# A change to a kernel

A Trainium2 kernel in raw Bass. Each change is traced through the code before it is run; then its result is given, and at the end why.

## The inputs

From the reference program:

~~~python
D_MODEL = 1024
BATCH = 1
SEQ = 256
DEPTH = 1
D_MIX = D_MODEL
D_CONV = D_MIX // 2
CONV_GROUPS = 8
D_GLA = D_MIX - D_CONV
GLA_HEADS = 4
HEAD_V = D_GLA // GLA_HEADS
HEAD_K = HEAD_V // 2
D_GLA_K = GLA_HEADS * HEAD_K
GATE_RANK = 16
GATE_NORMALIZER = 16.0
CHUNK = 64
D_FF = 2816
CONV_WIDTH = 3
EPS = 1e-6
SPLIT_SIZES = (D_CONV, D_CONV, D_CONV,
               D_GLA_K, D_GLA_K, D_GLA, D_GLA,
               GATE_RANK, GATE_RANK)
D_IN = sum(SPLIT_SIZES)
QBLK = 128
P_DIM = 256
MLA_HEADS = 8
Q_LORA = 256
KV_LORA = 128
NOPE_D = 64
ROPE_D = 32
V_D = 64
ROPE_THETA = 10000.0
ML_HEADS = 4
ML_HD = 128
ML_W = ML_HEADS * ML_HD
CONV_K = 4
MIX_W = MLA_HEADS * V_D + ML_W
IN_W = Q_LORA + KV_LORA + ROPE_D + ML_W + ML_W + ML_HEADS + ML_HEADS
N_GROUPS = 4
EXPERTS_PER_GROUP = 8
N_EXPERTS = N_GROUPS * EXPERTS_PER_GROUP
TOP_K = 2
D_EXPERT = 256
MOE_BLK = 128
_drawn_inputs = setup_inputs
def setup_inputs(seed=0):
    out = dict(first_inputs(seed))
    for name, value in second_inputs(seed + 1).items():
        if name != "x":
            out[name + "_2"] = value
    return out
def setup_inputs(seed=0):
    import zlib
    import numpy as np
    out = dict(_drawn_inputs(seed))
    spreads = {}
    factors = {'gate_bias_fwd': 2.871,
     'gate_bias_bwd': 2.804,
     'q_norm_g_2': 8.0,
     'kv_norm_g_2': 7.984,
     'conv_b_2': 3.882,
     'b_igate_2': 64.0,
     'mh_norm_g_2': 13.791,
     'ml_skip_2': 24.863,
     'b_router_group_2': 64.0,
     'b_router_expert_2': 42.057,
     'norm_ple_g_2': 64.0,
     'norm_ffn_g_2': 6.189}
    for name, (base, spread) in spreads.items():
        noise = np.random.default_rng([zlib.crc32(name.encode()), seed]).standard_normal(out[name].shape)
        drawn = base * np.exp(spread * noise) if base else spread * noise
        out[name] = jnp.asarray(drawn.astype(out[name].dtype))
    for name, factor in factors.items():
        out[name] = (out[name] * factor).astype(out[name].dtype)
    return out
~~~

## The kernel

This version passes the check below. Parts that the changes do not touch are left out, as marked.

~~~python
from contextlib import ExitStack
import numpy as np
import concourse.bass as bass
from concourse import mybir
F32 = mybir.dt.float32
F32R = mybir.dt.float32r
BF16 = mybir.dt.bfloat16
I32 = mybir.dt.int32
ALU = mybir.AluOpType
ACT = mybir.ActivationFunctionType
AX = mybir.AxisListType.X
P = 128
SEQ = 256
TB = SEQ // P
D = 1024
KD = D // P
# ... lines 17 to 26 left out
A_HEADS = 8
NOPE, ROPE, VD = 64, 32, 64
QL, KVL = 256, 128
HQ = NOPE + ROPE
A_SCALE = 1.0 / float(np.sqrt(NOPE + ROPE))
THETA = 10000.0
M_HEADS = 4
C2_KR, C2_XM, C2_Z, C2_I = QL + KVL, QL + KVL + ROPE, QL + KVL + ROPE + 512, QL + KVL + ROPE + 1024
N_EXP, N_GRP, EPG, F_EXP = 32, 4, 8, 256
COLS = 4
CAP = P // COLS
# ... lines 38 to 42 left out
UNIT = 4096
SLOTS = 6
# ... lines 45 to 50 left out
def build(nc, a, out):
    with ExitStack() as ctx:
        sems = {}
        STEPS = {
# ... lines 55 to 75 stand in the diff
        shared = {}
        for group, steps in STEPS.items():
# ... lines 78 to 81 left out
        def at(name, n):
            return n + shared[name][1] if name in shared else n
        def sig(name):
            name = shared[name][0] if name in shared else name
            if name not in sems:
                sems[name] = ctx.enter_context(nc.semaphore(name))
            return sems[name]
        def sb(name, shape, dt=F32):
            return ctx.enter_context(nc.sbuf_tensor(name, shape, dt))
        ps = ctx.enter_context(nc.psum_tensor("ps", [P, 8, 512], F32))
        x_tok = sb("x_tok", [P, TB, D])
        hh_at = -(-nc.sbuf_base // 32) * 32
        hh = sb("hh", [P, 2 * TB * D])
        hn = hh[:, 0:TB * D].rearrange("p (b d) -> p b d", b=TB)
        hT = hh[:, TB * D:2 * TB * D].rearrange("p (k t) -> p k t", k=KD)
        W_at = -(-nc.sbuf_base // 32) * 32
        W = sb("W", [P, SLOTS * UNIT])
# ... lines 99 to 101 left out
        ident = sb("ident", [P, P])
        ones = sb("ones", [P, P])
# ... lines 104 to 113 left out
        arena = sb("arena", [P, NAR])
# ... lines 115 to 124 left out
        off = [0]
        def take(n):
            o = off[0]
            off[0] += n
            assert off[0] <= NAR, off
            return arena[:, o:o + n]
        def v3(t, a_):
            return t.rearrange("p (a b) -> p a b", a=a_)
        def v4(t, a_, b_):
            return t.rearrange("p (a b c) -> p a b c", a=a_, b=b_)
# ... lines 135 to 168 left out
        off[0] = 0
        iot = take(SEQ)
# ... lines 171 to 181 stand in the diff
        sel4 = v3(take(512), 4)
# ... lines 183 to 189 stand in the diff
        FRONT = NAR - 4 * UNIT
        assert off[0] <= FRONT
        off[0] = FRONT
# ... lines 193 to 196 left out
        KEEP = off[0]
        assert (arena_at // 4 + KEEP) % 8 == 0
        w_up_hl = [v4(t, 4, KD) for t in split_pair("w_up", arena_at, KEEP, 4096)]
        uact_hl = [v4(t, 2, 2) for t in split_pair("uact", arena_at, KEEP + 8192, 1024)]
        hT_hl = [v3(t, KD) for t in split_pair("hT", W_at, 0, 2048)]
# ... lines 202 to 212 stand in the diff
        assert off[0] <= KEEP + UNIT
        off[0] = KEEP + UNIT
        cT = v3(take(768), 3)
# ... lines 216 to 218 left out
        assert off[0] <= KEEP + 2 * UNIT
        off[0] = KEEP + 2 * UNIT
# ... lines 221 to 223 left out
        hmt = v3(take(1024), 2)
        assert off[0] <= NAR
        off[0] = FRONT
        qTa = v3(take(2048), A_HEADS)
        v2 = v3(take(1024), 2)
        gat = v3(take(6 * 128 + 256), 4)
        assert off[0] <= KEEP
        sP = [v3(hn[:, 0, 512 * q:512 * q + 512], 2) for q in range(2)]
# ... lines 232 to 235 left out
        amx = [small[:, 8 + 2 * q:10 + 2 * q] for q in range(2)]
        asum = [small[:, 12 + 2 * q:14 + 2 * q] for q in range(2)]
# ... lines 238 to 245 stand in the diff
        rint = take(16).bitcast(I32)
        TEMP = off[0]
# ... lines 248 to 291 left out
        w_down = a["w_down"][0].rearrange("(k p) n -> p k n", p=P)
# ... lines 293 to 297 left out
        dense_low = [rounded(f"dense_low{s}", W_at, s * UNIT, UNIT) for s in RAW]
        dense_high = [rounded(f"dense_high{s}", W_at, s * UNIT, UNIT) for s in HIGH]
# ... lines 300 to 309 stand in the diff
        wpg = [ring(NCHUNK + 1 + h).rearrange("p (k n) -> p k n", k=KD) for h in range(2)]
        def panel(n):
            s = RAW[n % 4] * UNIT
            return W[:, s:s + UNIT].rearrange("p (k n) -> p k n", k=KD)
# ... lines 314 to 319 left out
        KV_AT = (((5, 0), (1, 0), (5, 256)), ((0, 0), (6, 0), (0, 256)))
# ... lines 321 to 324 left out
        def _(sp):
# ... lines 326 to 341 left out
            def load_down(i, s):
                sp.dma_start(DN[s], w_down[:, bass.ds(i * 2, 2), :]).then_inc(sig(f"down_landed{s}"), 16)
# ... lines 344 to 350 left out
            def reload(i, q):
                sp.wait_ge(sig("up_low"), i * 8 + 4 * q + 4)
# ... lines 353 to 368 stand in the diff
                reload(i, 0)
                reload(i, 1)
            reload(NPAIR // 2 - 1, 0)
# ... lines 372 to 378 stand in the diff
            sp.dma_start(wm[:, 2], a["w_mv_2"][0].rearrange("h d e -> d h e")).then_inc(sig("wm_landed"), 16)
            sp.dma_start(PAN[4], w_o[:, :, 0:512]).then_inc(sig("wo0_landed"), 16)
# ... lines 381 to 416 left out
        def _(pool):
# ... lines 418 to 435 left out
                               base=CH - 1, pattern=[[0, 2], [0, CH]], channel_multiplier=-1).then_inc(sig("mask_cut"), 1)
            pool.affine_select(out=mask2[:, :, CH:P], in_=mask2[:, :, CH:P], compare_op=ALU.is_ge, fill=0.0,
# ... lines 438 to 450 stand in the diff
                      allow_small_or_imprecise_dtypes=True).then_inc(sig("cleared2"), 1)
            pool.wait_ge(sig("cleared2"), n + 1)
            pool.affine_select(out=sel4[0:4], in_=sel4[0:4], compare_op=ALU.not_equal, fill=-1.0, base=0,
                               pattern=[[-1, 4], [0, P]], channel_multiplier=1).then_inc(sig("const2"), 1)
            pool.wait_ge(sig("const2"), 1)
            pool.affine_select(out=cmask[:, 0:P], in_=cmask[:, 0:P], compare_op=ALU.is_ge, fill=NEG, base=0,
                               pattern=[[1, P]], channel_multiplier=-1).then_inc(sig("const2"), 1)
            pool.wait_ge(sig("const2"), 2)
            pool.affine_select(out=ustrict, in_=ustrict, compare_op=ALU.is_gt, fill=0.0, base=0,
                               pattern=[[1, P]], channel_multiplier=-1).then_inc(sig("const2"), 1)
# ... lines 461 to 484 stand in the diff
            def link(ins, count=[0]):
                count[0] += 1
                ins.then_inc(sig("act_chain"), 1)
                act.wait_ge(sig("act_chain"), count[0])
            act.dma_start(prow[0:NROW, :], a["rows"]).then_inc(sig("rows_landed"), 16)
            act.dma_start(frow3, a["conv_ffn"][0].rearrange("t (r c) -> r t c", c=P)).then_inc(sig("frow_landed"), 16)
            def norm(r, halves=range(TB)):
                for b in halves:
# ... lines 493 to 500 left out
                    act.activation(stat[:, 4 * r + 2 + b:4 * r + 3 + b], stat[:, 4 * r + b:4 * r + b + 1], ACT.Sqrt,
                                   bias=epsc[:]).then_inc(sig("std_ready"), 1)
            def post_norm(r):
                for b in range(TB):
# ... lines 505 to 508 left out
                    act.activation(stat[:, c + 2:c + 3], stat[:, c:c + 1], ACT.Sqrt,
                                   bias=epsc[:]).then_inc(sig("ystd_ready"), 1)
# ... lines 511 to 591 left out
            def conv_mlp(p, q, h, more=True):
# ... lines 593 to 598 left out
                for g, c in ((0, cgt[q]), (1, cvt[q])):
                    for i in range(2):
                        w = cwp[q][:, 6 * g + 3 * i + 1:6 * g + 3 * i + 2]
                        act.activation(c[:, i, :], ps[:, 2 * q + g, 256 * i:256 * i + 256], ACT.Copy,
                                       scale=w).then_inc(sig("centre_done"), 1)
                act.wait_ge(sig(f"down_landed{q}"), h * 16 + 16)
                for i in range(2):
                    if not (isinstance(p, int) and p == 0):
                        act.wait_ge(sig("down_used"), p * 2 + i)
                    act.copy(w_dn_hl[0][:, i], DN[q][:, i]).then_inc(sig("down_high"), 1)
# ... lines 609 to 611 left out
                act.copy(uact_hl[0][:, q], uact[q]).then_inc(sig("uact_high"), 1)
# ... lines 613 to 617 left out
                conv_mlp(i * 2 + 2, 0, i + 1)
            conv_mlp(NPAIR - 2, 1, NPAIR // 2 - 1)
# ... lines 620 to 639 stand in the diff
            for h in range(2):
                act.wait_ge(sig("z2_done"), at("z2_done", h + 1))
                act.activation(szT[:, 2 * h:2 * h + 2, :], v3(ps[:, 2 + h, :], 2), ACT.Silu).then_inc(sig("sz_ready"), 1)
            for h in range(M_HEADS):
                act.wait_ge(sig("conv2_done"), at("conv2_done", h + 1))
# ... lines 645 to 651 stand in the diff
            for b in range(TB):
                act.wait_ge(sig("v2_done"), at("v2_done", b + 1))
                act.copy(v2[:, b, :], ps[:, b, :]).then_inc(sig("v2_ready"), 1)
            act.wait_ge(sig("ucol_ready"), at("ucol_ready", 1))
            act.activation(ufl, ufl, ACT.Exp, scale=-1.0).then_inc(sig("floor_ready"), 1)
            for h in range(2):
                act.wait_ge(sig("mq_done"), at("mq_done", h + 1))
                act.copy(mqT[:, 2 * h:2 * h + 2, :], v3(ps[:, 6 + h, :], 2)).then_inc(sig("mq_ready"), 1)
            for h in range(2):
                act.wait_ge(sig("mk_done"), at("mk_done", h + 1))
                act.mul(mkT[:, 2 * h:2 * h + 2, :], v3(ps[:, h, :], 2), float(P) ** -0.5).then_inc(sig("mk_ready"), 1)
            for b in range(TB):
                act.wait_ge(sig("mv_done"), at("mv_done", b + 1))
                act.copy(vext[:, b, :, 0:128], v3(ps[:, 3 - b, :], 4)).then_inc(sig("mv_ready"), 1)
# ... lines 666 to 668 left out
            for i in range(2 * 4 + 2):
                if i < 8:
                    b = i % 2
                    nk = P * (b + 1)
                    act.wait_ge(sig("s_ready"), i + 1)
                    for hh in range(2):
                        act.activation(sP[i % 2][:, hh, 0:nk], sP[i % 2][:, hh, 0:nk], ACT.Exp,
                                       bias=amx[i % 2][:, hh:hh + 1], accum_out=asum[i % 2][:, hh:hh + 1])\
# ... lines 677 to 683 left out
                if i >= 2 and i % 2 == 1:
                    hp = (i - 2) // 2
# ... lines 686 to 735 left out
        def _(dve):
            def link(ins, count=[0]):
                count[0] += 1
                ins.then_inc(sig("dve_chain"), 1)
                dve.wait_ge(sig("dve_chain"), count[0])
# ... lines 741 to 841 left out
            for tap in range(3):
                for t in range(4):
# ... lines 844 to 847 left out
                    else:
                        ins = dve.scalar_tensor_tensor(cv[:, t, :], src, w, cv[:, t, :], ALU.mult, ALU.add)
# ... lines 850 to 892 left out
            def conv_mlp(p, q, h, more=True):
# ... lines 894 to 911 left out
                for i in range(2):
                    dve.wait_ge(sig("down_high"), p * 2 + i + 1)
                    dve.tensor_tensor(w_dn_hl[1][:, i], DN[q][:, i], w_dn_hl[0][:, i].bitcast(F32),
                                      ALU.subtract).then_inc(sig("down_low"), 1)
# ... lines 916 to 929 left out
            conv_mlp(NPAIR - 2, 1, NPAIR // 2 - 1)
# ... lines 931 to 958 stand in the diff
                for n, o in ((QL, 0), (KVL, QL)):
# ... lines 960 to 978 stand in the diff
            dve.tensor_tensor(gb, gb, gz, ALU.add).then_inc(sig("gates_ready"), 1)
            for h in range(M_HEADS):
                dve.wait_ge(sig("xm_ready"), at("xm_ready", h // 2 + 1))
                for tap in range(4):
                    w = par_c("conv_w_2", 4 * tap + h)
                    src = xmT[:, h, tap:tap + 256]
                    if tap == 0:
                        link(dve.tensor_scalar(xcT[:, h, :], src, w, None, ALU.mult))
                    elif tap < 3:
                        link(dve.scalar_tensor_tensor(xcT[:, h, :], src, w, xcT[:, h, :], ALU.mult, ALU.add))
# ... lines 989 to 1011 stand in the diff
            for h in range(M_HEADS):
                dve.wait_ge(sig("negM_done"), at("negM_done", h // 2 + 1))
                m = ps[:, 4 + h // 2, 256 * (h % 2):256 * (h % 2) + 256]
                dve.scalar_tensor_tensor(wexp[:, h, 0:256], m, ucol[:, h:h + 1], cmask, ALU.add, ALU.add)\
                   .then_inc(sig("warg_half"), 1)
                dve.scalar_tensor_tensor(wexp[:, h, 256:384], m[:, 128:256], ucol[:, 4 + h:5 + h], cmask[:, 0:P],
# ... lines 1018 to 1020 left out
            def softmax_in(i):
                b = i % 2
                nk = P * (b + 1)
                dve.wait_ge(sig("s_done"), i + 1)
# ... lines 1025 to 1032 stand in the diff
                dve.wait_ge(sig("e_ready"), 2 * i + 2)
                link(dve.reciprocal(asum[i % 2], asum[i % 2]))
                dve.tensor_tensor(sP[i % 2][:, :, 0:nk], sP[i % 2][:, :, 0:nk],
                                  asum[i % 2].unsqueeze(2).broadcast_to([P, 2, nk]), ALU.mult).then_inc(sig("p_ready"), 1)
# ... lines 1037 to 1212 left out
        def _(pe):
# ... lines 1214 to 1306 left out
            for b in range(TB):
                for h in range(HEADS):
                    j, hh = divmod(h, 2)
# ... lines 1310 to 1312 left out
                for c in (2 * b, 2 * b + 1):
                    r = 64 * (c % 2)
                    for d in range(2):
# ... lines 1316 to 1318 left out
                        for h in range(HEADS):
                            j, hh = divmod(h, 2)
# ... lines 1321 to 1385 left out
                last.then_inc(sig("y_done"), 1)
# ... lines 1387 to 1413 stand in the diff
                    for i in range(2):
                        for k in range(KD):
                            last = pe.matmul(ps[:, banks[h], 256 * i:256 * i + 256], pan[:, k, (2 * h + i) * P:(2 * h + i + 1) * P],
# ... lines 1417 to 1423 stand in the diff
            pe.wait_ge(sig("cn_ready"), at("cn_ready", 4))
            for b in range(TB):
# ... lines 1426 to 1464 stand in the diff
            pe.wait_ge(sig("v2_done"), at("v2_done", 2))
            pe.sem_inc(sig("uq_used"), 1)
            pe.wait_ge(sig("gates_ready"), at("gates_ready", 1))
            pe.wait_ge(sig("qn_ready"), at("qn_ready", 4))
            pe.wait_ge(sig("qr_ready"), at("qr_ready", 4))
# ... lines 1470 to 1473 left out
            last.then_inc(sig("gT_done"), 1)
            for n in range(2):
# ... lines 1476 to 1479 left out
                last.then_inc(sig("negM_done"), 1)
# ... lines 1481 to 1498 left out
            for i in range(10):
                if i < 8:
                    hp, b = divmod(i, 2)
                    nk = P * (b + 1)
                    if i >= 2:
                        pe.wait_ge(sig("s_ready"), i - 1)
                    else:
# ... lines 1506 to 1512 stand in the diff
                if i < 8 and i % 2 == 0:
                    if h == 0:
# ... lines 1515 to 1519 left out
                    pe.matmul(ps[:, 6, 256:384], mkT[:, h, P:SEQ], mqT[:, h, P:SEQ], start=True, stop=True).then_inc(sig("qk_done"), 1)
# ... lines 1521 to 1541 left out
                if i >= 2:
                    g = i - 2
                    hp, b = divmod(g, 2)
# ... lines 1545 to 1637 left out
            def turn(n):
# ... lines 1639 to 1688 left out
            for b in range(TB):
                pe.wait_ge(sig("hT_ready"), 4 * 4 + 2 * b + 2)
                for half in range(2):
                    landed_chunk(NCHUNK + 1 + half)
                    for k in range(KD):
                        last = pe.matmul(ps[:, 4 + 2 * b + half, :], hT[:, k, b * P:(b + 1) * P], wpg[half][:, k, :],
# ... lines 1695 to 1701 stand in the diff
def kernel(**inputs):
    import numpy as _np
# ... lines 1704 to 1708 left out
    laid_out = {name: inputs[name] for name in _INS}
    laid_out["rows"] = _np.concatenate([_np.asarray(inputs[name]).reshape(-1, P) for name, _ in ROWS])
    up = _np.concatenate([_np.asarray(inputs[name])[0] for name in ("w_gate_e_2", "w_up_e_2")], axis=2)
    up = up.reshape(NGRP8, COLS, UPC, 2, P, 2 * F_EXP).transpose(0, 2, 4, 1, 3, 5).reshape(NGRP8, UPC, P, UNIT)
    down = _np.asarray(inputs["w_down_e_2"])[0].reshape(NGRP8, COLS, DNC, P, D).transpose(0, 2, 3, 1, 4).reshape(NGRP8, DNC, P, UNIT)
# ... lines 1714 to 1719 stand in the diff
        args[name] = nc.dram_tensor(f"in_{name}_dram", a.shape, _mybir.dt.from_np(a.dtype), kind="ExternalInput").ap()
    out = nc.dram_tensor("out_0_dram", (1, SEQ, D), F32, kind="ExternalOutput").ap()
# ... lines 1722 to 1724 left out
~~~

## The check

Each version is built for the chip and then run in the instruction-level simulator with its race detector on. The run must end, and the outputs must be finite and agree with the reference within bounds. A version can fail by a data race, a semaphore race, a deadlock, NaN or inf, wrong values, a read of memory that it has not written, or a refusal by the build. The simulator fills memory that was never written with NaN and refuses most reads of bytes that still belong to an earlier tile.

## Change 1, to the kernel above

~~~diff
--- before.py
+++ after.py
@@ -55,21 +55,20 @@
             "pe_mix1": (("lr_done", 1), ("q_done", 1), ("pre_done", 2), ("k_done", 1), ("v_done", 2), ("gc_done", 2),
                         ("scores_done", 4), ("kot_done", 2), ("gv_done", 2), ("kv_done", 3), ("gb_done", 2),
                         ("o_done", 2), ("go_done", 2), ("onT_done", 2)),
-            "pe_mix2": (("icol_done", 1), ("c_done", 2), ("if_done", 1), ("kr_done", 1), ("xm_done", 2), ("cT_done", 2),
-                        ("z2_done", 2), ("qa_done", 4), ("ka_done", 4), ("v2_done", 2), ("gT_done", 1), ("negM_done", 2),
+            "pe_mix2": (("c_done", 2), ("xm_done", 2), ("cT_done", 2), ("turned_done", 1), ("z2_done", 2), ("qa_done", 4), ("ka_done", 4), ("v2_done", 2), ("gT_done", 1), ("negM_done", 2),
                         ("mq_done", 2), ("mk_done", 2), ("mv_done", 2)),
             "pe_route": (("hmT_done", 2), ("y2_done", 2), ("logits_done", 1), ("pT_done", 1), ("rank_done", 1)),
             "act_mix1": (("lr_ready", 1), ("q_ready", 1), ("ln_ready", 1), ("k_ready", 1), ("v_ready", 2),
                          ("exp_ready", 4), ("gc_ready", 2), ("kot_ready", 2), ("gb_ready", 2),
                          ("osq_ready", 1), ("ostd_ready", 1), ("sgo_ready", 2)),
-            "act_mix2": (("cstd_ready", 1), ("gln_ready", 1), ("cs_ready", 2), ("xm_ready", 2), ("sz_ready", 2),
+            "act_mix2": (("cs_ready", 1), ("cstd_ready", 1), ("gln_ready", 1), ("xm_ready", 2), ("sz_ready", 2),
                          ("xc_ready", 4), ("qn_ready", 4), ("kn_ready", 4), ("v2_ready", 2), ("floor_ready", 1),
                          ("mq_ready", 2), ("mk_ready", 2), ("mv_ready", 2), ("wexp_ready", 4)),
             "dve_mix1": (("z_ready", 2), ("rest_half", 1), ("cum_ready", 1), ("qk_ready", 6), ("PT_ready", 4),
                          ("m_ready", 2), ("conv_a", 9), ("ya_ready", 1), ("oms_ready", 1), ("on_ready", 2),
                          ("yb_ready", 2)),
-            "dve_mix2": (("icol_ready", 1), ("cn_ready", 4), ("gz_ready", 2), ("cT_ready", 2), ("gates_ready", 1),
-                         ("conv2_done", 4), ("kr_ready", 1), ("qr_ready", 4), ("ucol_ready", 1)),
+            "dve_mix2": (("gz_ready", 2), ("cn_ready", 4), ("gk_ready", 4), ("cT_ready", 2), ("kr_ready", 1), ("csq_ready", 1),
+                         ("gi_ready", 1), ("gates_ready", 1), ("conv2_done", 4), ("qr_ready", 4), ("ucol_ready", 1)),
             "dve_route": (("hmn_ready", 8), ("ym_ready", 2), ("rt_clear", 2), ("pT_ready", 1), ("gsub_ready", 1),
                           ("msub_ready", 1), ("sel_ready", 1)),
         }
@@ -171,11 +170,11 @@
         ustrict = take(P)
         wr = v3(take(288), KD)
         brt = take(36)
-        bif = take(2)
-        sgn = take(1)
-        icol = take(1)
-        invrow = take(32)
-        wif = v3(take(64), KD)
+        bif = take(8)
+        invf = take(16)
+        quarter = v3(take(32), 2)
+        pos = take(2)
+        off[0] += -off[0] % 8
         cwp = [take(12) for _ in range(2)]
         bns = v3(take(48), 8)
         ROUTE = off[0]
@@ -183,7 +182,6 @@
         cmask = take(256)
         amask = take(256)
         onesr = take(256)
-        posi = onesr
         ptok = v3(take(512), 2)
         PTOK = off[0] - 512
         frow3 = hn[0:44, 0, 0:3 * P].rearrange("r (t c) -> r t c", t=3)
@@ -202,11 +200,16 @@
         w_dn_hl = [v3(t, 2) for t in split_pair("w_down", W_at, UNIT, 2048)]
         assert KEEP + 8192 + 2048 <= NAR
         off[0] = KEEP
-        cosT = take(256)
-        sinT = take(256)
+        csq = take(256)
+        off[0] += 256
         region = take(1536)
-        krw = v3(region[:, 0:256], KD)
-        uqw = region[:, 256:768].rearrange("p (k h c) -> p k h c", k=2, h=A_HEADS)
+        ang, turns, arg, sc = (v4(region[:, 64 * n:64 * n + 64], TB, 2) for n in range(4))
+        trig = v3(region[:, 256:384], TB)
+        krt = v3(region[:, 384:512], TB)
+        kro = [v4(region[:, 512 + 64 * n:576 + 64 * n], TB, 2) for n in range(2)]
+        ift = v3(region[:, 640:656], TB)
+        flog = v3(region[:, 656:664], TB)
+        ptk = region[:, 664:666]
         cn = v3(region[:, 768:1536], 2)
         wexp = v3(region, 4)
         kTa = v3(take(2048), A_HEADS)
@@ -238,8 +241,6 @@
         hden = small[:, 16:18]
         mmv = v3(small[:, 18:34], 8)
         mstd = small[:, 34:42]
-        ang, angr = hmt[:, 0, 0:256], hmt[:, 0, 256:512]
-        rtb = [hmt[:, 1, 0:512], hmt[:, 0, 0:512]]
         off[0] = ROUTE
         RK = v3(take(64), 2)
         WK = v3(take(64), 2)
@@ -300,10 +301,10 @@
         w_in2 = a["w_in_2"][0].rearrange("(k p) n -> p k n", p=P)
         w_o = a["w_o_2"][0].rearrange("(k p) n -> p k n", p=P)
         w_pg = a["w_ple_gate_2"][0].rearrange("(k p) n -> p k n", p=P)
-        wA = W[:, 5 * UNIT:6 * UNIT][:, 0:KD * 416].rearrange("p (k n) -> p k n", k=KD)
+        wA = W[:, 5 * UNIT:6 * UNIT][:, 0:KD * 424].rearrange("p (k n) -> p k n", k=KD)
         PAN = [W[:, s * UNIT:(s + 1) * UNIT].rearrange("p (k n) -> p k n", k=KD) for s in range(SLOTS)]
-        uq = W[:, 2 * UNIT:2 * UNIT + 1536].rearrange("p (k n) -> p k n", k=2)
-        ukv = W[:, 2 * UNIT + 1536:2 * UNIT + 2560]
+        uq = W[:, 2 * UNIT:2 * UNIT + 2048].rearrange("p (k n) -> p k n", k=2)
+        ukv = W[:, 2 * UNIT + 2048:2 * UNIT + 3072]
         wm = W[:, 3 * UNIT:3 * UNIT + 1536].rearrange("p (m h e) -> p m h e", m=3, h=M_HEADS)
         w_moe = a["w_moe"]
         wple = ring(PLE_AT)[:, 0:2048].rearrange("p (k n) -> p k n", k=2)
@@ -353,16 +354,15 @@
                 load_up(i * 2 + q + 2, q)
                 sp.wait_ge(sig("down_low"), i * 4 + 2 * q + 2)
                 load_down(i * 2 + q + 2, q)
-            sp.dma_start(wA, w_in2[:, :, 0:416]).then_inc(sig("a2_landed"), 16)
+            sp.dma_start(wA, a["w_a2"]).then_inc(sig("a2_landed"), 16)
             sp.wait_ge(sig("x_ready"), 2)
-            for dst, src in ((wif, w_in2[:, :, C2_I:C2_I + 8]),
-                             (wr[:, :, 0:N_GRP], a["w_router_group_2"][0].rearrange("(k p) n -> p k n", p=P)),
+            for dst, src in ((wr[:, :, 0:N_GRP], a["w_router_group_2"][0].rearrange("(k p) n -> p k n", p=P)),
                              (wr[:, :, N_GRP:36], a["w_router_expert_2"][0].rearrange("(k p) n -> p k n", p=P)),
                              (brt[:, 0:N_GRP], a["b_router_group_2"][0:1, :].broadcast_to([P, N_GRP])),
                              (brt[:, N_GRP:36], a["b_router_expert_2"][0:1, :].broadcast_to([P, N_EXP])),
-                             (bif[0:4, 0:1], a["b_igate_2"][0:1, :].rearrange("a h -> h a")),
-                             (bif[0:4, 1:2], a["b_fgate_2"][0:1, :].rearrange("a h -> h a")),
-                             (posi[64:96, :].bitcast(I32), a["positions_2"][0:1, :].broadcast_to([ROPE, SEQ])),
+                             (bif[:, 0:4], a["b_igate_2"][0:1, :].broadcast_to([P, M_HEADS])),
+                             (bif[:, 4:8], a["b_fgate_2"][0:1, :].broadcast_to([P, M_HEADS])),
+                             (pos.bitcast(I32), a["pos_tok"]),
                              (ptok, a["p_2"][0, 0].rearrange("(b p) c -> p b c", p=P))):
                 sp.dma_start(dst, src).then_inc(sig("small_landed"), 16)
             with sp.Fori(0, NPAIR // 2 - 1) as i:
@@ -372,7 +372,7 @@
             sp.wait_ge(sig("mlp_done"), 1)
             sp.dma_start(PAN[0], w_in2[:, :, C2_XM:C2_XM + 512]).then_inc(sig("xm_landed"), 16)
             sp.dma_start(PAN[1], w_in2[:, :, C2_Z:C2_Z + 512]).then_inc(sig("zw_landed"), 16)
-            sp.dma_start(uq, a["w_uq_2"][0].rearrange("(k p) n -> p k n", p=P)).then_inc(sig("uq_landed"), 16)
+            sp.dma_start(uq, a["w_uq_tok"]).then_inc(sig("uq_landed"), 16)
             sp.dma_start(ukv, a["w_ukv_2"][0]).then_inc(sig("uq_landed"), 16)
             sp.dma_start(wm[:, 0], a["w_mq_2"][0].rearrange("h d e -> d h e")).then_inc(sig("wm_landed"), 16)
             sp.dma_start(wm[:, 1], a["w_mk_2"][0].rearrange("h d e -> d h e")).then_inc(sig("wm_landed"), 16)
@@ -438,13 +438,13 @@
                                base=-CH, pattern=[[0, 2], [0, CH]], channel_multiplier=1).then_inc(sig("mask_cut"), 1)
             pool.wait_ge(sig("x_ready"), 2)
             n = 0
-            for t, v in ((sel4, 0.0), (cmask, 0.0), (amask, 0.0), (sgn[64:96, :], 1.0), (ustrict, 1.0), (onesr[0:4], 1.0)):
+            for t, v in ((sel4, 0.0), (cmask, 0.0), (amask, 0.0), (ustrict, 1.0), (onesr[0:4], 1.0), (quarter[:, 0, :], 0.0), (quarter[:, 1, :], 0.25)):
                 pool.memset(t, v).then_inc(sig("cleared2"), 1)
                 n += 1
                 pool.wait_ge(sig("cleared2"), n)
             for i in range(ROPE // 2):
                 inv = float(np.float32(1.0) / np.float32(np.float32(THETA) ** (np.float32(2 * i) / np.float32(ROPE))))
-                pool.memset(invrow[0:1, i:ROPE:ROPE // 2], inv).then_inc(sig("cleared2"), 1)
+                pool.memset(invf[:, i:i + 1], inv).then_inc(sig("cleared2"), 1)
                 n += 1
                 pool.wait_ge(sig("cleared2"), n)
             pool.iota(iot, pattern=[[1, SEQ]], base=0, channel_multiplier=0,
@@ -461,24 +461,13 @@
             pool.wait_ge(sig("const2"), 3)
             pool.memset(amask[0:64, P + CH:2 * P], NEG).then_inc(sig("const2"), 1)
             pool.wait_ge(sig("const2"), 4)
-            pool.memset(sgn[64:80, :], -1.0).then_inc(sig("const2"), 1)
-            pool.wait_ge(sig("const2"), 5)
             pool.wait_ge(sig("mlp_done"), 1)
             pool.memset(xmT[:, :, 0:3], 0.0).then_inc(sig("edges_ready"), 1)
             pool.wait_ge(sig("edges_ready"), 1)
             pool.memset(vext[:, :, :, 128:129], 1.0).then_inc(sig("edges_ready"), 1)
             pool.wait_ge(sig("edges_ready"), 2)
-            pool.wait_ge(sig("a2_landed"), 16)
-            for o, i in ((0, 16), (16, 0)):
-                pool.tensor_copy(krw[:, :, o:o + 16], wA[:, :, C2_KR + i:C2_KR + i + 16]).then_inc(sig("krw_ready"), 1)
-            pool.wait_ge(sig("uq_landed"), 32)
-            uqh = uq.rearrange("p k (h c) -> p k h c", h=A_HEADS)
-            for o, i in ((0, 16), (16, 0)):
-                for k in range(2):
-                    pool.tensor_copy(uqw[:, k, :, o:o + 16], uqh[:, k, :, NOPE + i:NOPE + i + 16]).then_inc(sig("uqw_ready"), 1)
             pool.wait_ge(sig("kr_ready"), at("kr_ready", 1))
-            pool.wait_ge(sig("uqw_ready"), 4)
-            pool.tensor_copy(kTa[64:96, 1:A_HEADS, :], kTa[64:96, 0:1, :].broadcast_to([ROPE, A_HEADS - 1, SEQ]))\
+            pool.tensor_copy(kTa[64:128, 1:A_HEADS, :], kTa[64:128, 0:1, :].broadcast_to([2 * ROPE, A_HEADS - 1, SEQ]))\
                 .then_inc(sig("krope_spread"), 1)
         @block.scalar
         def _(act):
@@ -620,20 +609,18 @@
             conv_mlp(NPAIR - 1, 0, NPAIR // 2, more=False)
             post_norm(1)
             norm(2)
-            act.wait_ge(sig("c_done"), at("c_done", 2))
-            for b in range(TB):
+            act.wait_ge(sig("ang_ready"), 1)
+            act.activation(sc, arg, ACT.Sin).then_inc(sig("cs_ready"), 1)
+            for b in range(TB):
+                act.wait_ge(sig("gz_ready"), at("gz_ready", b + 1))
                 for n, o in ((QL, 0), (KVL, QL)):
                     c = 48 + 2 * b + (o > 0)
                     link(act.activation(junk[:, 0:n], ps[:, 2 + b, o:o + n], ACT.Square, scale=float(n) ** -0.5,
                                         accum_out=stat[:, c:c + 1]))
             act.activation(stat[:, 48:52], stat[:, 48:52], ACT.Sqrt, bias=epsc[:]).then_inc(sig("cstd_ready"), 1)
-            act.wait_ge(sig("gz_ready"), at("gz_ready", 2))
-            link(act.activation(gat[0:4, 2, :], gat[0:4, 1, :], ACT.Abs))
-            link(act.activation(gat[0:4, 2, :], gat[0:4, 2, :], ACT.Exp, scale=-1.0))
-            act.activation(gat[0:4, 2, :], gat[0:4, 2, :], ACT.Ln, bias=1.0).then_inc(sig("gln_ready"), 1)
-            act.wait_ge(sig("ang_ready"), 1)
-            act.activation(cosT[64:96, :], cosT[64:96, :], ACT.Sin).then_inc(sig("cs_ready"), 1)
-            act.activation(sinT[64:96, :], sinT[64:96, :], ACT.Sin, scale=sgn[64:96, :]).then_inc(sig("cs_ready"), 1)
+            link(act.activation(flog, ift[:, :, 4:8], ACT.Abs))
+            link(act.activation(flog, flog, ACT.Exp, scale=-1.0))
+            act.activation(flog, flog, ACT.Ln, bias=1.0).then_inc(sig("gln_ready"), 1)
             for h in range(2):
                 act.wait_ge(sig("xm_done"), at("xm_done", h + 1))
                 act.copy(xmT[:, 2 * h:2 * h + 2, 3:259], v3(ps[:, 6 + h, :], 2)).then_inc(sig("xm_ready"), 1)
@@ -645,7 +632,7 @@
                 act.activation(xcT[:, h, :], xcT[:, h, :], ACT.Silu, bias=par_c("conv_b_2", h)).then_inc(sig("xc_ready"), 1)
             for hp in range(4):
                 act.wait_ge(sig("qa_done"), at("qa_done", hp + 1))
-                act.copy(qTa[0:64, 2 * hp:2 * hp + 2, :], v3(ps[0:64, 2 * (hp % 2), :], 2)).then_inc(sig("qn_ready"), 1)
+                act.mul(qTa[0:64, 2 * hp:2 * hp + 2, :], v3(ps[0:64, hp, :], 2), A_SCALE).then_inc(sig("qn_ready"), 1)
             for hp in range(4):
                 act.wait_ge(sig("ka_done"), at("ka_done", hp + 1))
                 act.copy(kTa[0:64, 2 * hp:2 * hp + 2, :], v3(ps[0:64, 4 + hp, :], 2)).then_inc(sig("kn_ready"), 1)
@@ -931,28 +918,28 @@
             conv_mlp(NPAIR - 1, 0, NPAIR // 2, more=False)
             post_norm(1)
             norm(2, "norm_mix_g_2")
-            R0, R1 = 64, 96
-            dve.wait_ge(sig("small_landed"), 16 * 9)
-            dve.wait_ge(sig("icol_done"), at("icol_done", 1))
-            dve.tensor_copy(icol[R0:R1], ps[R0:R1, 7, 0:1]).then_inc(sig("icol_ready"), 1)
-            dve.wait_ge(sig("icol_ready"), at("icol_ready", 1))
-            link(dve.tensor_copy(ang[R0:R1, :], posi[R0:R1, :].bitcast(I32)))
-            link(dve.tensor_scalar(ang[R0:R1, :], ang[R0:R1, :], icol[R0:R1], None, ALU.mult))
+            dve.wait_ge(sig("small_landed"), 16 * 8)
+            dve.wait_ge(sig("const2"), 4)
             TWO_PI = 2 * np.pi
             HI = 6.28125
             LO = float(TWO_PI - HI)
             MAGIC = 12582912.0
             LIM = 3.1415925
-            for dst, turn in ((sinT, 0.0), (cosT, 0.25)):
-                t = dst[R0:R1, :]
-                link(dve.tensor_scalar(t, ang[R0:R1, :], float(1 / TWO_PI), turn, ALU.mult, ALU.add))
-                link(dve.tensor_scalar(t, t, MAGIC, MAGIC, ALU.add, ALU.subtract))
-                link(dve.scalar_tensor_tensor(angr[R0:R1, :], t, -HI, ang[R0:R1, :], ALU.mult, ALU.add))
-                link(dve.scalar_tensor_tensor(t, t, -LO, angr[R0:R1, :], ALU.mult, ALU.add))
-                if turn:
-                    link(dve.tensor_scalar(t, t, float(np.pi / 2), None, ALU.add))
-                link(dve.tensor_scalar(t, t, LIM, -LIM, ALU.min, ALU.max))
+            each = quarter.unsqueeze(1).broadcast_to([P, TB, 2, ROPE // 2])
+            link(dve.tensor_copy(ptk, pos.bitcast(I32)))
+            link(dve.tensor_tensor(ang, ptk.unsqueeze(2).unsqueeze(3).broadcast_to([P, TB, 2, ROPE // 2]),
+                                   invf.unsqueeze(1).unsqueeze(1).broadcast_to([P, TB, 2, ROPE // 2]), ALU.mult))
+            link(dve.scalar_tensor_tensor(turns, ang, float(1 / TWO_PI), each, ALU.mult, ALU.add))
+            link(dve.tensor_scalar(turns, turns, MAGIC, MAGIC, ALU.add, ALU.subtract))
+            link(dve.scalar_tensor_tensor(arg, turns, -HI, ang, ALU.mult, ALU.add))
+            link(dve.scalar_tensor_tensor(arg, turns, -LO, arg, ALU.mult, ALU.add))
+            link(dve.tensor_scalar(arg[:, :, 1, :], arg[:, :, 1, :], float(np.pi / 2), None, ALU.add))
+            link(dve.tensor_scalar(arg, arg, LIM, -LIM, ALU.min, ALU.max))
             dve.sem_inc(sig("ang_ready"), 1)
+            for b in range(TB):
+                dve.wait_ge(sig("c_done"), at("c_done", b + 1))
+                dve.tensor_tensor(ift[:, b, :], ps[:, 2 + b, QL + KVL + ROPE:QL + KVL + ROPE + 8], bif,
+                                  ALU.add).then_inc(sig("gz_ready"), 1)
             dve.wait_ge(sig("cstd_ready"), at("cstd_ready", 1))
             link(dve.reciprocal(stat[:, 48:52], stat[:, 48:52]))
             for b in range(TB):
@@ -960,19 +947,37 @@
                     c = 48 + 2 * b + (o > 0)
                     dve.tensor_scalar(cn[:, b, o:o + n], ps[:, 2 + b, o:o + n], stat[:, c:c + 1], None,
                                       ALU.mult).then_inc(sig("cn_ready"), 1)
+            dve.wait_ge(sig("cs_ready"), at("cs_ready", 1))
+            half = [TB, 2, ROPE // 2]
+            kr = ps[:, 2:4, QL + KVL:QL + KVL + ROPE].rearrange("p b (n c) -> p b n c", n=2)
+            sin, cos = (sc[:, :, n:n + 1, :].broadcast_to([P] + half) for n in range(2))
+            link(dve.tensor_tensor(kro[0], kr, cos, ALU.mult))
+            for n in range(2):
+                link(dve.tensor_tensor(kro[1][:, :, n, :], kr[:, :, 1 - n, :], sc[:, :, 0, :], ALU.mult))
+            for n, op in ((0, ALU.subtract), (1, ALU.add)):
+                dve.tensor_tensor(krt.rearrange("p b (d n c) -> p b d n c", d=2, n=2)[:, :, :, n, :],
+                                  kro[0][:, :, n:n + 1, :].broadcast_to([P] + half),
+                                  kro[1][:, :, n:n + 1, :].broadcast_to([P] + half), op).then_inc(sig("gk_ready"), 1)
+            tq = trig.rearrange("p b (d n c) -> p b d n c", d=2, n=2)
+            dve.tensor_scalar(tq[:, :, 0], cos, A_SCALE, None, ALU.mult).then_inc(sig("gk_ready"), 1)
+            for n, sign in ((0, -A_SCALE), (1, A_SCALE)):
+                ins = dve.tensor_scalar(tq[:, :, 1, n, :], sc[:, :, 0, :], sign, None, ALU.mult)
+                if n == 0:
+                    link(ins)
+            ins.then_inc(sig("gk_ready"), 1)
+            dve.wait_ge(sig("gln_ready"), at("gln_ready", 1))
+            dve.scalar_tensor_tensor(ift[:, :, 4:8], ift[:, :, 4:8], 0.0, flog, ALU.min, ALU.subtract).then_inc(sig("flog_ready"), 1)
             gi, gz, gl, gb = (gat[0:4, n, :] for n in range(4))
-            dve.wait_ge(sig("if_done"), at("if_done", 1))
-            for n in range(2):
-                dve.tensor_scalar(gat[0:4, n, :], ps[0:4, 5, 256 * n:256 * n + 256], bif[0:4, n:n + 1], None,
-                                  ALU.add).then_inc(sig("gz_ready"), 1)
             for b in range(TB):
                 dve.wait_ge(sig("cT_done"), at("cT_done", b + 1))
                 dve.tensor_tensor(cT[:, :, b * P:(b + 1) * P], v3(ps[:, b, 0:384], 3),
                                   par_c("q_norm_g_2", 0, 3).unsqueeze(2).broadcast_to([P, 3, P]), ALU.mult)\
                    .then_inc(sig("cT_ready"), 1)
-            dve.wait_ge(sig("gz_ready"), at("gz_ready", 2))
-            dve.wait_ge(sig("gln_ready"), at("gln_ready", 1))
-            link(dve.scalar_tensor_tensor(gz, gz, 0.0, gl, ALU.min, ALU.subtract))
+            dve.wait_ge(sig("turned_done"), at("turned_done", 1))
+            dve.tensor_copy(kTa[64:128, 0, :], ps[64:128, 4, 0:256]).then_inc(sig("kr_ready"), 1)
+            dve.tensor_copy(csq[64:128, :], ps[64:128, 4, 256:512]).then_inc(sig("csq_ready"), 1)
+            dve.tensor_copy(gat[0:4, 0:2, :], v3(ps[0:4, 5, :], 2)).then_inc(sig("gi_ready"), 1)
+            dve.wait_ge(sig("gi_ready"), at("gi_ready", 1))
             link(dve.tensor_tensor_scan(gb, onesr[0:4], gz, 0.0, ALU.mult, ALU.add))
             link(dve.tensor_tensor(gi, gi, gb, ALU.subtract))
             link(dve.tensor_tensor_scan(gz, onesr[0:4], gi, 0.0, ALU.mult, ALU.max))
@@ -989,23 +994,10 @@
                     else:
                         dve.scalar_tensor_tensor(xcT[:, h, :], src, w, xcT[:, h, :], ALU.mult, ALU.add)\
                            .then_inc(sig("conv2_done"), 1)
-            def rope(dst, plain, swapped, n, signal):
-                c, s_ = (v[R0:R1, :].unsqueeze(1).broadcast_to([ROPE, n, SEQ]) for v in (cosT, sinT))
-                link(dve.tensor_tensor(rt[0], plain, c, ALU.mult))
-                link(dve.tensor_tensor(rt[1], swapped, s_, ALU.mult))
-                dve.tensor_tensor(dst, rt[0], rt[1], ALU.add).then_inc(sig(signal), 1)
-                dve.wait_ge(sig(signal), at(signal, rope_n.setdefault(signal, 0) + 1))
-                rope_n[signal] += 1
-            rope_n = {}
-            dve.wait_ge(sig("cs_ready"), at("cs_ready", 2))
-            dve.wait_ge(sig("kr_done"), at("kr_done", 1))
-            rt = [v3(t[R0:R1, 0:256], 1) for t in rtb]
-            rope(kTa[R0:R1, 0:1, :], v3(ps[R0:R1, 4, 0:256], 1), v3(ps[R0:R1, 4, 256:512], 1), 1, "kr_ready")
-            rt = [v3(t[R0:R1, :], 2) for t in rtb]
             for hp in range(4):
                 dve.wait_ge(sig("qa_done"), at("qa_done", hp + 1))
-                bank = 2 * (hp % 2)
-                rope(qTa[R0:R1, 2 * hp:2 * hp + 2, :], v3(ps[R0:R1, bank, :], 2), v3(ps[R0:R1, bank + 1, :], 2), 2, "qr_ready")
+                dve.tensor_tensor(qTa[64:128, 2 * hp:2 * hp + 2, :], v3(ps[64:128, hp, :], 2),
+                                  csq[64:128, :].unsqueeze(1).broadcast_to([2 * ROPE, 2, SEQ]), ALU.mult).then_inc(sig("qr_ready"), 1)
             dve.wait_ge(sig("gT_done"), at("gT_done", 1))
             link(dve.tensor_copy(ucol, ps[:, 2, 0:8]))
             dve.tensor_copy(ufl, ps[:, 2, 8:16]).then_inc(sig("ucol_ready"), 1)
@@ -1025,8 +1017,8 @@
                 if i >= 2:
                     dve.wait_ge(sig("pt_done"), i - 1)
                 m = amask[:, P:2 * P] if b == 0 else amask
-                link(dve.scalar_tensor_tensor(sP[i % 2][:, :, 0:nk], v3(ps[:, i % 2, 0:2 * nk], 2), A_SCALE,
-                                              m.unsqueeze(1).broadcast_to([P, 2, nk]), ALU.mult, ALU.add))
+                link(dve.tensor_tensor(sP[i % 2][:, :, 0:nk], v3(ps[:, i % 2, 0:2 * nk], 2),
+                                       m.unsqueeze(1).broadcast_to([P, 2, nk]), ALU.add))
                 dve.tensor_reduce(amx[i % 2], sP[i % 2][:, :, 0:nk], AX, ALU.max, negate=True).then_inc(sig("s_ready"), 1)
             def softmax_out(i):
                 nk = P * (i % 2 + 1)
@@ -1387,27 +1379,13 @@
             pe.wait_ge(sig("y_done"), 4)
             pe.sem_inc(sig("mlp_done"), 2)
             norm(2)
-            pe.wait_ge(sig("small_landed"), 16 * 9)
-            pe.wait_ge(sig("const2"), 5)
-            pe.matmul(ps[64:96, 7, 0:1], invrow[0:1, :], ones[0:1, 0:1], start=True, stop=True).then_inc(sig("icol_done"), 1)
             pe.wait_ge(sig("a2_landed"), 16)
             for b in range(TB):
                 for k in range(KD):
-                    last = pe.matmul(ps[:, 2 + b, 0:QL + KVL], hT[:, k, b * P:(b + 1) * P], wA[:, k, 0:QL + KVL],
+                    last = pe.matmul(ps[:, 2 + b, 0:424], hT[:, k, b * P:(b + 1) * P], wA[:, k, :],
                                      start=(k == 0), stop=(k == KD - 1))
                 last.then_inc(sig("c_done"), 1)
-            for n in range(2):
-                for k in range(KD):
-                    last = pe.matmul(ps[0:4, 5, 256 * n:256 * n + 256], wif[:, k, 4 * n:4 * n + 4], hT[:, k, :],
-                                     start=(k == 0), stop=(k == KD - 1))
-            last.then_inc(sig("if_done"), 1)
-            pe.wait_ge(sig("krw_ready"), 2)
-            for n in range(2):
-                for k in range(KD):
-                    w = wA[:, k, C2_KR:C2_KR + ROPE] if n == 0 else krw[:, k, :]
-                    last = pe.matmul(ps[64:96, 4, 256 * n:256 * n + 256], w, hT[:, k, :], start=(k == 0), stop=(k == KD - 1))
-            last.then_inc(sig("kr_done"), 1)
-            pe.wait_ge(sig("kr_done"), at("kr_done", 1))
+            pe.wait_ge(sig("c_done"), at("c_done", 2))
             pe.sem_inc(sig("a2_used"), 1)
             def tiles(pan, banks, rhs, signal):
                 for h in range(2):
@@ -1417,7 +1395,6 @@
                                              rhs[:, k, :], start=(k == 0), stop=(k == KD - 1))
                     last.then_inc(sig(signal), 1)
             pe.wait_ge(sig("xm_landed"), 16)
-            pe.wait_ge(sig("icol_ready"), at("icol_ready", 1))
             tiles(PAN[0], (6, 7), hT, "xm_done")
             pe.wait_ge(sig("xm_done"), at("xm_done", 2))
             pe.sem_inc(sig("xm_used"), 1)
@@ -1426,39 +1403,40 @@
                 for k in range(3):
                     last = pe.transpose(ps[:, b, k * P:(k + 1) * P], cn[:, b, k * P:(k + 1) * P], ident[:])
                 last.then_inc(sig("cT_done"), 1)
+            pe.wait_ge(sig("gk_ready"), at("gk_ready", 4))
+            for b in range(TB):
+                for n, t in ((0, krt), (1, trig)):
+                    pe.matmul(ps[64:128, 4, 256 * n + b * P:256 * n + (b + 1) * P], t[:, b, :], ident[:], start=True, stop=True)
+            pe.wait_ge(sig("flog_ready"), 1)
+            for b in range(TB):
+                for n in range(2):
+                    last = pe.transpose(ps[0:4, 5, 256 * n + b * P:256 * n + (b + 1) * P], ift[:, b, 4 * n:4 * n + 4], ident[:])
+            last.then_inc(sig("turned_done"), 1)
             pe.wait_ge(sig("zw_landed"), 16)
             tiles(PAN[1], (2, 3), hT, "z2_done")
             pe.wait_ge(sig("z2_done"), at("z2_done", 2))
             pe.sem_inc(sig("zw_used"), 1)
             pe.wait_ge(sig("cT_ready"), at("cT_ready", 2))
             pe.wait_ge(sig("uq_landed"), 32)
-            pe.wait_ge(sig("uqw_ready"), 4)
             for hp in range(4):
-                bank = 2 * (hp % 2)
-                if hp >= 2:
-                    pe.wait_ge(sig("qn_ready"), at("qn_ready", hp - 1))
-                    pe.wait_ge(sig("qr_ready"), at("qr_ready", hp - 1))
-                elif hp == 1:
+                if hp == 2:
                     pe.wait_ge(sig("sz_ready"), at("sz_ready", 2))
                 for hh in range(2):
                     h = 2 * hp + hh
                     for k in range(2):
-                        pe.matmul(ps[0:HQ, bank, 256 * hh:256 * hh + 256], uq[:, k, h * HQ:(h + 1) * HQ], cT[:, k, :],
-                                  start=(k == 0), stop=(k == 1))
-                    for k in range(2):
-                        last = pe.matmul(ps[64:96, bank + 1, 256 * hh:256 * hh + 256], uqw[:, k, h, :], cT[:, k, :],
+                        last = pe.matmul(ps[:, hp, 256 * hh:256 * hh + 256], uq[:, k, h * P:(h + 1) * P], cT[:, k, :],
                                          start=(k == 0), stop=(k == 1))
                 last.then_inc(sig("qa_done"), 1)
             for hp in range(4):
-                free = (("kr_ready", 1), ("gz_ready", 2), ("xm_ready", 1), ("xm_ready", 2))[hp]
+                free = (("csq_ready", 1), ("gi_ready", 1), ("xm_ready", 1), ("xm_ready", 2))[hp]
                 pe.wait_ge(sig(free[0]), at(*free))
                 for hh in range(2):
                     h = 2 * hp + hh
                     last = pe.matmul(ps[0:NOPE, 4 + hp, 256 * hh:256 * hh + 256], ukv[:, h * P:h * P + NOPE], cT[:, 2, :],
                                      start=True, stop=True)
                 last.then_inc(sig("ka_done"), 1)
-            pe.wait_ge(sig("qn_ready"), at("qn_ready", 3))
-            pe.wait_ge(sig("qr_ready"), at("qr_ready", 3))
+            pe.wait_ge(sig("qn_ready"), at("qn_ready", 2))
+            pe.wait_ge(sig("qr_ready"), at("qr_ready", 2))
             for b in range(TB):
                 pe.matmul(ps[:, b, :], cT[:, 2, b * P:(b + 1) * P], ukv.rearrange("p (h c) -> p h c", h=A_HEADS)[:, :, NOPE:P],
                           start=True, stop=True).then_inc(sig("v2_done"), 1)
@@ -1506,7 +1484,7 @@
                         pe.wait_ge(sig("mk_ready"), at("mk_ready", i + 1))
                     for hh in range(2):
                         h = 2 * hp + hh
-                        last = pe.matmul(ps[:, i % 2, nk * hh:nk * hh + nk], qTa[0:HQ, h, b * P:(b + 1) * P], kTa[0:HQ, h, 0:nk],
+                        last = pe.matmul(ps[:, i % 2, nk * hh:nk * hh + nk], qTa[:, h, b * P:(b + 1) * P], kTa[:, h, 0:nk],
                                          start=True, stop=True)
                     last.then_inc(sig("s_done"), 1)
                 h = i // 2
@@ -1695,7 +1673,7 @@
                                          start=(k == 0), stop=(k == KD - 1))
                     last.then_inc(sig("pg_done"), 1)
 _INS = ["x", "norm_mix_post", "norm_ffn_post", "w_in", "gate_up_fwd", "gate_up_bwd", "w_out", "w_up",
-        "conv_ffn", "w_down", "p_2", "positions_2", "w_in_2", "w_uq_2", "w_ukv_2", "w_mq_2", "w_mk_2", "w_mv_2",
+        "conv_ffn", "w_down", "p_2", "w_in_2", "w_ukv_2", "w_mq_2", "w_mk_2", "w_mv_2",
         "b_igate_2", "b_fgate_2", "w_o_2", "w_router_group_2", "b_router_group_2", "w_router_expert_2",
         "b_router_expert_2", "w_ple_2", "w_ple_gate_2",
         "final_norm_g_2"]
@@ -1714,6 +1692,12 @@
     laid_out["w_moe"] = _np.concatenate([up, down], axis=1)
     lr = _np.asarray(inputs["w_in"])[0][:, C_LR:C_LR + 32].reshape(KD, P, 32).transpose(1, 0, 2)
     laid_out["w_lr"] = _np.concatenate([lr[:, :, 0:16], lr[:, :, 0:16], lr[:, :, 16:32]], axis=2)
+    w2 = _np.asarray(inputs["w_in_2"])[0]
+    laid_out["w_a2"] = _np.concatenate([w2[:, 0:C2_XM], w2[:, C2_I:C2_I + 8]], axis=1).reshape(KD, P, C2_XM + 8).transpose(1, 0, 2)
+    uq = _np.asarray(inputs["w_uq_2"])[0].reshape(2, P, A_HEADS, HQ)
+    h = HQ - ROPE // 2
+    laid_out["w_uq_tok"] = _np.concatenate([uq, uq[:, :, :, h:HQ], uq[:, :, :, NOPE:h]], axis=3).transpose(1, 0, 2, 3).reshape(P, 2, A_HEADS * P)
+    laid_out["pos_tok"] = _np.asarray(inputs["positions_2"]).reshape(TB, P).T
     for name, value in laid_out.items():
         a = _np.ascontiguousarray(value)
         arrays[f"in_{name}_dram"] = a
~~~

### Trace

1. The diff in order.
   - Semaphore tables: pe_mix2, act_mix2 and dve_mix2 are reordered; `turned_done`, `gk_ready`, `csq_ready`, `gi_ready` are added; `icol_*`, `if_done`, `kr_done` go.
   - Constants: `bif` becomes 8 wide; `invf`, `quarter`, `pos` are new; `posi` goes.
   - KEEP region: `csq`, a 256 gap, and `ang/turns/arg/sc/trig/krt/kro/ift/flog/ptk` inside `region`.
   - W: `wA` 416 to 424 columns; `uq` 2048; `ukv` shifted.
   - SP: `w_a2`, `w_uq_tok`, `pos_tok`; eight small loads.
   - Pool: new memsets, swap copies removed, `kTa` spread to 64 rows.
   - ACT: Sin before the squares, gates in token layout, `qn` scaled.
   - DVE: angles in token layout, rope on k, tables, copies, q product.
   - PE: 424-wide product, transposes into banks 4 and 5, 128-row q and score products.
   - Host: layouts.

2. Region arithmetic. `ang..sc` take 0:256, `trig` 256:384, `krt` 384:512, `kro` 512:640, `ift` 640:656, `flog` 656:664, `ptk` 664:666, `cn` 768:1536. All disjoint. `v4(...,TB,2)` on 64 gives [P,2,2,16]; `krt` is [P,2,64]; `ift` [P,2,8]; `flog` [P,2,4] equals `ift[:, :, 4:8]`. `csq` plus the gap plus 1536 is 2048, as the former `cosT`, `sinT`, `region` were, so later offsets stay.

3. Constants. Before: 2+1+1+32+64 = 100. After: 8+16+32+2 = 58 plus padding of at most 7, so ROUTE does not rise. `off[0] += -off[0] % 8` keeps a multiple of 8. Space closes.

4. W bytes. 8 x 424 = 3392 <= 4096; `uq` and `ukv` end at 3072 <= 4096 in slot 2. `wA` free shape [P,8,424] matches `w_a2`: C2_XM = 416, plus 8. `w_uq_tok` is (P,2,1024); `uq` is [P,2,1024]. Per head: 96 columns, then 80:96, then 64:80. So rows 64:96 are rope halves a,b and rows 96:128 are b,a.

5. The small loads: wr two, brt two, bif two, pos, ptok = 8, times 16 = 128. DVE waits `16 * 8`; PE's old wait on 9 is gone. Does any omitted reader still want 144? The omitted lines cannot be inspected; every printed one says 8. PE's later use of `wr` follows DVE work that comes after the wait, as far as printed. `pos` DMA: `pos_tok` is (128,2) int32, `pos.bitcast(I32)` [P,2]; `a["pos_tok"]` is created with the array's own dtype, and the old direct positions load used the same bitcast. Column b, partition p is position b*128+p, the token layout of bank 2+b. The DMA is issued after `x_ready` 2, as before.

6. Pool. Tuple: sel4, cmask, amask, ustrict, onesr, two quarters = 7, then 16 invf memsets, each with `n` incremented, then the iota waits n+1. `quarter[:, 0, :]` is [P,16]. Consistent. `const2`: affine 1,2,3, memset 4; the `sgn` fifth is gone. DVE waits `const2` 4, which follows all cleared memsets through Pool's own waits. `invf`, `quarter` and `onesr` are therefore ordered for DVE. PE's old 5 is removed with its matmul; do later users of `ustrict` or `sel4` on PE lose a wait? `sel4` feeds the negM products, after `gates_ready`, which DVE signals after its `const2` wait; that is transitive. `x_ready` orders these writes against earlier owners exactly as for neighbours.

7. Is Pool's `kr_ready` wait enough for `kTa[64:128, 1:8]`? It reads head 0, written by the DVE copy that increments `kr_ready`. The shape 64 x 7 x 256 agrees. Earlier, Pool also waited on `uq_landed`, `a2_landed` and `krw_ready`; no remaining Pool instruction reads those buffers. `kTa` sits after region, at KEEP+2048 up to KEEP+UNIT: MLP memory (`w_up_hl`), already finished when DVE writes it after the norm chain.

8. First DVE writes into `region`: `ptk`, `ang`, `turns` at KEEP+512 onward overlap `w_up_hl[0]`, read by PE during the MLP. Formerly the first writes here were `icol`, outside, then `ang` in `hmt` and `sinT` at KEEP+256, after `icol_done`. That removed wait went through PE. What orders the new write? DVE runs `post_norm(1)` first, which consumes `y_done` results from the last down products; those follow the up products on the in-order PE, and matmuls complete in program order. `norm(2)` additionally needs `y`. The old `cosT` bytes had the same history except via `icol_done`. So PE's reads are finished. Other engines' accesses: ACT wrote `w_up_hl[0]` and DVE the low parts, all consumed before PE's products. The bodies of `post_norm` are partly left out, but they normalise the banks, so `y_done` must precede.

9. DVE angle chain: `each` is [P,2,2,16]; `invf.unsqueeze(1).unsqueeze(1)` gives [P,1,1,16], `ptk` [P,2,1,1]; all broadcast. `turns` = ang/2π + {0,.25}, rounded by MAGIC, then `arg` = ang − turns·HI − turns·LO, with π/2 added at index 1. That is sin at 0, cos at 1, clipped to ±LIM. Each is linked, and `sem_inc` after the last link is ordered. ACT waits `ang_ready`, computes `sc`, signals `cs_ready`.

10. Shared sums. ACT order in mix2: cs, cstd, gln, xm, sz, xc, qn, kn. The program runs Sin, Sqrt, Ln, xm copies, sz, xc; matches. DVE order in the table: gz 2, cn 4, gk 4, cT 2, kr, csq, gi, gates, conv2, qr, ucol. Program: gz per b; cn 4; gk two, one, one = 4; cT 2; kr, csq, gi; gates; conv2; qr. Matches. PE order: c 2, xm 2, cT 2, turned 1, z2 2, qa 4, ka 4, v2; program: c, xm, cT, turned, z2, qa, ka, v2. Matches.

11. Could prefixes be met out of order by engine completion? Each shared counter has a single incrementing engine. DVE's `kr`, `csq`, `gi` share the engine with no link between; ScalarE and VectorE queues are strict FIFO, so increments keep that order.

12. PSUM. `kr = ps[:, 2:4, 384:416]` reads banks 2,3; c_done 2 closed by the gz loop. Does ACT Square on bank 2 collide with DVE? ACT waits `gz_ready` b+1 before reading bank 2+b. For b=0, DVE meanwhile adds from bank 3: a different bank. DVE then waits `cstd_ready` before touching both again. PE at that time writes 6,7. For b=0, PE still writes bank 3 while ACT reads bank 2. Closed.

13. `z2` writes banks 2,3 after `turned_done` issue; PE waited `cn_ready` 4 and `gk_ready` 4, which follows the DVE reads of `kr`: the first product is linked, and the two `kro[1]` reads are linked. Closed.

14. `gk` data: `krt` shape [:, :, :, n, :] on [P,2,2,2,16] is [P,2,2,16]; `kro[0][:, :, n:n+1, :]` broadcast over d is [P,2,2,16]. n=0: a·cos − b·sin; n=1: b·cos + a·sin; duplicated across d. `kro[1][n]` = kr[1−n]·sin: n=0 holds b·sin, n=1 a·sin. Correct. `kr[:, :, 1-n, :]` is one PSUM input; `cos` in SBUF. `trig`: d=0 cos·scale for both n; d=1: −sin, +sin. Score rows: a·cos·k0 + b·cos·k1, plus rows 96:112 b·(−sin)·k0, 112:128 a·sin·k1. This equals q-rot · k-rot: (a cos − b sin)k0 + (b cos + a sin)k1. Correct. The nope part is scaled by `act.mul(..., A_SCALE)`, so the dropped score scale is replaced on both parts.

15. The DVE increment with `sign`: n=0 is linked, the last increments gk to 4. The preceding unlinked writes each increment; `krt` writes disjoint columns.

16. `flog`: ACT reads `ift` after both gz waits. DVE: min(f,0) − ln(1+exp(−|f|)) into `ift[4:8]`, in place, after `gln_ready`. PE waits `flog_ready` 1, then transposes [P,4] into ps[0:4,5]. Banks 4 and 5 free? They were last used by norm/MLP, and PE's old kr and if products wrote them at the same stage. The krt matmul: out [64,128] = krt.T @ I at partitions 64:128; `start=True` clears bits only, and each region is written singly. Fine.

17. Engine balance: PE waits `flog_ready`, which needs `gln_ready`, which needs gz; no cycle. ACT's `xm` copies come after gln, needing xm_done, already issued. DVE's cT needs cT_done, before turned. DVE copies of bank 4 wait `turned_done`; `gi` from bank 5 likewise. ps[0:4,5] to `gat[0:4, 0:2]`: shape [4,2,256]. `gi`, `gz` then follow the old scan. `gi` wait precedes the scan. `gl` is no longer read.

18. q products: banks 0..3. hp 0,1 into banks 0,1 need cT reads done: `cT_ready` 2 waited. hp 2,3 need `sz_ready` 2 for banks 2,3. ka into banks 4,5 waits `csq_ready` and `gi_ready`: bank 4's DVE reads are kr and csq, both before it in FIFO. `qr` writes qTa 64:128 with `csq[64:128]`: was csq written with a wait on DVE? `gi_ready` is a later count on the same counter, waited before the scan. ACT and DVE both read bank hp, at partitions 0:64 and 64:128: different quadrants, clean.

19. v2 into banks 0,1 waits qn 2 and qr 2: banks 0,1 read out. gT writes bank 2 after `qn_ready` 4 and `qr_ready` 4. Score product uses full 128 rows of qTa and kTa; the kTa spread reaches PE through omitted lines where `krope_spread` was waited before; rows 96:128 are the same instruction's. Head 0 comes from `kr_ready`, implied.

20. `wexp` overlays `region` [0:1536]; DVE writes it after `negM_done`, after PE read krt, trig, ift; ACT's reads of `sc` inputs finished at gln. Closed. `uq` in slot 2: reused after `uq_used`, post v2. `a2_used` after c_done 2 only; wA has no other reader now that Pool's copies are gone. Closed.

21. `mlp_done` reloading of slot 2 for uq is unchanged. `rtb` in `hmt` goes, with no printed user. fp32 transposes into PSUM are written fp32. Host index `h` = 80; `w_uq_2[0]` reshapes (256,768). Legal.

22. No printed line yields a fault. The riskiest access is the early DVE write of `ptk`/`ang` over `w_up_hl`, with the `icol_done` wait gone; it closes through `post_norm(1)`'s dependence on `y_done`. Second is the omitted `small_landed` readers. Forecast: it passes.

Verdict before the run: it passes the check (chance of passing: 77 in 100).

### Result

The version failed with a data race.

~~~text
RaceCondition: Single-core race (core 0)
READ(arena) without proper synchronization with prior op WRITE(arena) which is Pool instruction #48, but this READ is only synchronized with Pool instructions through #47.
Prior Instruction I-547 :  PL Memset wait:S[mlp_done]>=1 out=[dt.float32@arena_set+11648:[[19072, 128], [259, 4], [1, 3]]] mode=Const constant=0  update:S[edges_ready]++1
Current Instruction I-2036 : DVE TensorScalarPtr wait:S[act_mix2]>=4 out=[dt.float32@arena_set+16000:[[19072, 128], [1, 256]]] in=[dt.float32@arena_set+11648:[[19072, 128], [1, 256]], dt.float32@par_set+44:[[128, 128], [1, 1]]] op0=AluOpType.mult reverse0=False op1=AluOpType.bypass reverse1=False apply_transpose=False is_tensor_scalar_addr=False is_scalar_tensor_tensor=False is_tensor_tensor_scan=False negate_second_output=False  update:S[dve_chain]++1
~~~

## Trying a fix

The message pairs Pool's I-547, the memset of `xmT[:, :, 0:3]` that raises `edges_ready`, with DVE's I-2036, the tap 0 product of head 0. That read of `xmT[:, h, tap:tap + 256]` starts in the edge columns, but DVE waits only for `act_mix2` 4, which is `xm_ready` 1. Before the change Pool raised `krw_ready` after both edge memsets, and PE waited for `krw_ready` 2 before `xm_done`; ACT and DVE inherited the order. The removal of `pe.wait_ge(sig("krw_ready"), 2)` with the swap copies set the fault off. The same chain covered the ones in `vext[:, :, :, 128:129]`, likely read by PE. A repair has to supply the order for the memset of `xmT`, and for that of `vext` if no other wait orders it. A wait for `edges_ready` 2 on PE before the `xm_done` products does so for PE, ACT and DVE; a wait on DVE alone for 1 would leave `vext` open.

~~~diff
--- before.py
+++ after.py
@@ -1396,4 +1396,5 @@
                     last.then_inc(sig(signal), 1)
             pe.wait_ge(sig("xm_landed"), 16)
+            pe.wait_ge(sig("edges_ready"), 2)
             tiles(PAN[0], (6, 7), hT, "xm_done")
             pe.wait_ge(sig("xm_done"), at("xm_done", 2))
~~~

PE passes the new wait only after both edge memsets, so `xm_done`, ACT's `xm_ready` and DVE's taps all follow them. Pool needs `mlp_done`, raised earlier by PE, and nothing from the later products, so no cycle arises; the count of 2 is the one Pool itself waits for. No shared counter or space changes. The remaining risk is another order that the removed waits supplied, in a part that is left out or that the first race hid. Chance of passing: 86 in 100.

The patched version passed the check.

The run confirms that the wait removes the race and deadlocks nothing; the patched version was not run on a chip. It cures the fault but adds more order than needed: PE's `xm` products touch neither `xmT` nor `vext`, and ACT's copies write only columns `3:259` of `xmT`, yet both wait for both memsets. "a wait on DVE alone for 1 would leave `vext` open" is unproven and guesses at left-out readers: Pool's `kTa` copy follows both memsets, so a wait on `krope_spread` would cover `vext`.

## Why change 1 failed

The deciding rule is on the Trainium skill's big-picture page: engines run independently and order only through semaphores. ACT's `xm_ready` vouches for ACT's copy into columns `3:259`, and for Pool's memset only if something ahead of it has waited on Pool. In the passing kernel that was PE's wait on `krw_ready`, which served the swap copies and carried the edge memsets along.

A chip has the hazard too: a late Pool memset would leave stale edge values under the convolution. How often timing would expose it is not run.

The trace in hindsight. Step 7 went wrong. It asked whether Pool's remaining copy needed the removed waits, and answered "no remaining Pool instruction reads those buffers". Its list of Pool's old waits is also wrong: Pool only incremented `krw_ready`, and its own wait was on `uqw_ready`. The other end of `krw_ready` was never examined: PE waited on it, and everything PE did afterwards inherited Pool's work ahead of it.

Step 10 only lists `conv2` in an order. No step examined what the DVE convolution reads, though `src = xmT[:, h, tap:tap + 256]` is printed beside the `xm_ready` wait. Setting that against `xmT[:, :, 0:3]` on Pool and `3:259` on ACT shows two writers and a wait on only one. In the failing version no printed line of DVE, ACT or PE waits on `edges_ready`; the patched version adds that wait on PE.

Step 17 looked at the `xm` copies only for deadlock, and step 6 carried transitive order only through `const2`, which precedes the memset. Step 22's "No printed line yields a fault" is therefore false. The risk it ranked highest, the removed `icol_done` wait, was not what the run reported, and the patched version passes without it.

To carry over. When a change deletes a producer's instructions and the wait on them, list everything that producer did earlier in program order, and check that each later reader or writer of the same bytes on another engine still has a semaphore path from it, direct or through other engines. For a buffer filled by two engines, match each part of the read to a semaphore path from its own writer.
